# A change to a kernel

A Trainium2 kernel in raw Bass. Each change is traced through the code before it is run; then its result is given, and at the end why.

## The inputs

From the reference program:

~~~python
D_MODEL = 1024
BATCH = 1
SEQ = 256
DEPTH = 1
PLE_DIM = 256
MIX_WIDTH = D_MODEL
HG_WIDTH = D_MODEL // 2
HG_HEADS = 4
HG_DK = HG_WIDTH // HG_HEADS
HG_DV = HG_WIDTH // HG_HEADS
HG_CHUNK = 64
SB_WIDTH = MIX_WIDTH - HG_WIDTH
SB_HEADS = 8
SB_DH = SB_WIDTH // SB_HEADS
SB_BLOCK = 128
D_FF = -(-8 * D_MODEL // (3 * 256)) * 256
IN_COLS = 4 * HG_WIDTH + 3 * SB_WIDTH
EPS = 1e-6
D_MIX = D_MODEL
D_LRU = D_MIX // 2
LRU_HEADS = 8
LRU_HEAD_DIM = D_LRU // LRU_HEADS
CONV_WIDTH = 4
LRU_C = 8.0
D_GLA = D_MIX - D_LRU
GLA_HEADS = 4
GLA_DV = D_GLA // GLA_HEADS
GLA_DK = GLA_DV // 2
GLA_GATE_RANK = 16
GLA_GATE_NORM = 16.0
GLA_CHUNK = 64
N_GROUPS = 4
EXPERTS_PER_GROUP = 8
N_EXPERTS = N_GROUPS * EXPERTS_PER_GROUP
TOP_K = 2
D_EXPERT = D_MODEL // 2
MOE_BLOCK = 256
D_IN_PROJ = 2 * D_LRU + 2 * GLA_HEADS * GLA_DK + 2 * D_GLA + GLA_GATE_RANK
_drawn_inputs = setup_inputs
def setup_inputs(seed=0):
    out = dict(first_inputs(seed))
    for name, value in second_inputs(seed + 1).items():
        if name != "x":
            out[name + "_2"] = value
    return out
def setup_inputs(seed=0):
    import zlib
    import numpy as np
    out = dict(_drawn_inputs(seed))
    spreads = {}
    factors = {'conv_b_2': 3.393,
     'lru_br_2': 23.312,
     'lru_bi_2': 7.56,
     'gla_ba_2': 8.0,
     'b_coarse_2': 28.581,
     'b_fine_2': 8.0}
    for name, (base, spread) in spreads.items():
        noise = np.random.default_rng([zlib.crc32(name.encode()), seed]).standard_normal(out[name].shape)
        drawn = base * np.exp(spread * noise) if base else spread * noise
        out[name] = __import__('jax').numpy.asarray(drawn.astype(out[name].dtype))
    for name, factor in factors.items():
        out[name] = (out[name] * factor).astype(out[name].dtype)
    return out
~~~

## The kernel

This version passes the check below. Parts that the changes do not touch are left out, as marked.

~~~python
from contextlib import ExitStack
import concourse.bass as bass
from concourse import mybir
F32 = mybir.dt.float32
F32R = mybir.dt.float32r
I32 = mybir.dt.int32
U32 = mybir.dt.uint32
ALU = mybir.AluOpType
ACT = mybir.ActivationFunctionType
AX = mybir.AxisListType
P = 128
EPS = 1e-6
# ... lines 13 to 15 left out
def build_program(nc, d, out):
    T, D = d["x"].shape[1:]
    KT = D // P
    TT = T // P
    D_FF = d["w_down"].shape[1]
    IN1 = d["w_in"].shape[2]
# ... lines 22 to 24 left out
    HT = HW // P
# ... lines 26 to 35 left out
    NE, _, DE = d["w_gate_2"].shape[1:]
# ... lines 37 to 40 left out
    WIN = 32
# ... lines 42 to 44 left out
    CH = 2048
    assert (T, D, DE, NE) == (256, 1024, 512, 32) and HW == 512
    ctx = ExitStack()
    with ctx:
# ... lines 49 to 59 stand in the diff
            sqs += sq_pairs
            outs += out_tiles
        for layers in ((("proj1", IN1 // 512), ("proj2", IN2 // 512)),
# ... lines 63 to 72 left out
        done = 0
        for layer, n in (("wout1", 6), ("ffn", KT), ("pgate", 4), ("proj2", KT), ("wout2", 4)):
# ... lines 75 to 83 stand in the diff
        shared["yp_lo"] = ("yp_lo", 1)
        levels = 8
        for engine, steps in (
# ... lines 87 to 94 left out
                           ("e21_ready", 1), ("xs_out", 8), ("fin_sc", 2))),
# ... lines 96 to 102 stand in the diff
                           ("a2_ready", 1), ("lru_m", 1), ("u_ready", 1), ("lru_h", 4),
# ... lines 104 to 107 left out
                           ("perm_set", 2), ("fin_copy", 1), ("fin_sq", 2), ("fin_bias", 1), ("fin_mul", 4))),
# ... lines 109 to 116 stand in the diff
                          ("crow_done", 1), ("lg_done", 1), ("rank_done", 1), ("xs_done", 8),
                          ("comb_done", 1)))):
            done = 0
# ... lines 120 to 123 left out
        def sem(name):
            name, _ = shared.get(name, (name, 0))
            if name not in sems:
                sems[name] = ctx.enter_context(nc.semaphore(name))
            return sems[name]
        def with_float32r(name, shape):
            at = -(-nc.sbuf_base // 32) * 32
            plain = sb(name, shape)
            return plain, nc.alloc_sbuf_tensor_at(name + "_r", shape, F32R, offset=at)
        Wlo, Wlo_r = with_float32r("Wlo", [P, 6 * CH])
        Whi, Whi_r = with_float32r("Whi", [P, 6 * CH])
        slot = [Wlo[:, i * CH:(i + 1) * CH] for i in range(6)]
# ... lines 136 to 142 stand in the diff
                                          offset=nc.sbuf_base - KT * T * 4)
        hT = sb("hT", [P, KT * T])
        mixin = sb("mixin", [P, KT * T])
        G4 = sb("G4", [P, HT * T])
        T4, T4_r = with_float32r("T4", [P, HT * T])
        V4 = sb("V4", [P, TT * HW])
        SV4 = sb("SV4", [P, TT * HW])
        S4 = sb("S4", [P, HT * T])
        SX2 = sb("SX2", [P, HT * P])
        rms = sb("rms", [P, HT * T])
        uT = R24[:, 0:KT * T]
        sq = R24[:, KT * T:2 * KT * T]
        xk = R24[:, 2 * KT * T:3 * KT * T]
        mixT = Whi[:, 5 * CH:6 * CH]
        zb = Whi[:, 0:3072]
        lb_ = Whi[:, 3072:6144]
        ident = sb("ident", [P, P])
# ... lines 160 to 175 left out
        small = sb("small", [P, 64])
# ... lines 177 to 181 left out
        VO, at = {}, 0
# ... lines 183 to 186 left out
        def v(name, k=0):
            return vec[:, VO[name] + k:VO[name] + k + 1]
        bank = [ctx.enter_context(nc.psum_tensor(f"bank{i}", [P, 512], F32)) for i in range(4)]
        acc = ctx.enter_context(nc.psum_tensor("acc", [P, 4, 512], F32))
        bank += [acc[:, i, :] for i in range(4)]
        def tile(region, k, n=1):
            return region[:, k * T:(k + n) * T]
        def half(region, k, t):
            return region[:, k * T + t * P:k * T + (t + 1) * P]
# ... lines 196 to 206 left out
        def upto(name, value=1):
            _, before = shared.get(name, (name, 0))
            return sem(name), value + before
        def signal_free(e, engine):
            for name in FREE[engine]:
# ... lines 212 to 218 stand in the diff
        PROJ2_ORDER = (0, 1, 4, 5, 6, 7, 2, 3, 8, 9)
        IN2_FULL = IN2 // 256 * 256
        HALF = CH // 2
        def sp_load(sp, layer, i, j):
            name, w, _, sl = layer[:4]
            sp.dma_start(slot[sl[j]].rearrange("p (k n) -> p k n", k=KT),
                         w.rearrange("(k p) n -> p k n", p=P)[:, :, bass.ds(i * 512 + j * 256, 256)]
                         ).then_inc(sem(f"{name}_full{j}"), 16)
# ... lines 227 to 246 left out
        def act_hi(act, layer, i, j):
            name, sl, parts = layer[0], layer[3], layer[4]
            act.wait_ge(*upto(f"{name}_full{j}", i * 16 + 16))
            for h in range(2):
                c = slice(h * HALF, (h + 1) * HALF)
                act.activation(slot_r[parts[2 * j]][:, c], slot[sl[j]][:, c], ACT.Copy
                               ).then_inc(sem(f"{name}_hi{j}"), 1)
        def dve_lo(dve, layer, i, j):
            name, sl, parts = layer[0], layer[3], layer[4]
            for h in range(2):
                c = slice(h * HALF, (h + 1) * HALF)
                dve.wait_ge(*upto(f"{name}_hi{j}", i * 2 + (h + 1)))
                dve.tensor_tensor(slot_r[parts[2 * j + 1]][:, c], slot[sl[j]][:, c],
                                  slot_r[parts[2 * j]][:, c].bitcast(F32), ALU.subtract
                                  ).then_inc(sem(f"{name}_lo{j}"), 1)
        def act_first(act, layer):
            for j in range(2):
                act_hi(act, layer, 0, j)
        def dve_first(dve, layer):
            for j in range(2):
                dve_lo(dve, layer, 0, j)
# ... lines 268 to 284 left out
        def act_source(act, name, src, at, ready):
            for b in range(4):
                ready(b)
                act.activation(tile(R24_r[:, at[0]:at[0] + KT * T], 2 * b, 2), tile(src, 2 * b, 2),
                               ACT.Copy).then_inc(sem(f"{name}_src_hi"), 1)
# ... lines 290 to 296 left out
        def pe_chunk(pe, b, parts, at, name, ready=None, between=None):
# ... lines 298 to 331 left out
        def rms_of(name):
            at = {"nsb": T, "npost": 2 * T, "nfpost": 2 * T}.get(name, 0)
            return rms[:, at:at + T]
        def act_square(act, name, b, src, dst):
            act.activation(tile(dst, 2 * b, 2), src, ACT.Square).then_inc(sem(f"{name}_sq"), 1)
# ... lines 337 to 355 left out
        NORM_BANK = {"npost": 6, "nffn": 7, "nfpost": 7, "nmix2": 7}
        BAND = T // 4
        def token_rms(name):
            at = 2 * T + BAND * tuple(NORM_BANK).index(name)
            return rms[:, at:at + BAND]
        def token_ss(name):
# ... lines 362 to 367 stand in the diff
            for k in range(KT):
                if k % 2 == 0:
                    pe.wait_ge(*upto(f"{name}_sq", k // 2 + 1))
                for g in range(4):
                    mm = pe.matmul(token_ss(name)[g * 32:(g + 1) * 32, :], ones[:, 0:32],
                                   tile(squares, k)[:, g * BAND:(g + 1) * BAND],
                                   start=(k == 0), stop=(k == KT - 1))
            mm.then_inc(sem(f"{name}_ss"), 1)
        def pe_token_row(pe, name):
            pe.wait_ge(*upto(f"{name}_rinv"))
            for g in range(4):
# ... lines 379 to 384 stand in the diff
        def dve_token_rinv(dve, name):
            dve.wait_ge(*upto(f"{name}_rms"))
            dve.reciprocal(token_rms(name), token_rms(name)).then_inc(sem(f"{name}_rinv"), 1)
        def dve_rinv(dve, name):
            dve.wait_ge(*upto(f"{name}_rms"))
            dve.reciprocal(rms_of(name), rms_of(name)).then_inc(sem(f"{name}_rinv"), 1)
        def dve_norm(dve, name, src, gain, dst, n):
            dve_rinv(dve, name)
            dve.wait_ge(*upto(f"{name}_rinv"))
            for k in range(n):
# ... lines 395 to 400 stand in the diff
        og_sq = projR[:, 0:HT * T]
        og_rms, og_scale = rms[:, 0:T], acc[:, :, 0:T]
        pick = ntri_ge
# ... lines 404 to 464 left out
        sil, hid = V4[2 * WIN:P, 0:256], V4[2 * WIN:P, 256:512]
# ... lines 466 to 512 left out
        NF = D_FF // 256
        ada_w = d["w_ada_2"][0].rearrange("(k p) n -> p k n", p=P)
        ADA_B = 6 * D // CH
# ... lines 516 to 520 left out
        ADA_REST = [(b, k) for k in range(KT) for b in range(1, ADA_B)]
# ... lines 522 to 532 left out
        def _(sp):
# ... lines 534 to 552 left out
            for j in range(2):
                sp.wait_ge(*upto(f"proj1_lo{j}", IN1 // 512 * 2))
# ... lines 555 to 559 left out
            def ada_rest(m):
                b, k = ADA_REST[m]
                if m >= 2:
                    sp.wait_ge(*upto("ada_mac", m - 1))
                sp.dma_start(ada_raw[m % 2], ada_w[:, k, b * CH:(b + 1) * CH]
# ... lines 565 to 576 stand in the diff
                if i:
                    sp.wait_ge(*upto("down_lo", i))
                sp.dma_start(slot[4].rearrange("p (k n) -> p k n", k=2),
                             ffn_d[:, bass.ds(i * 2, 2), :]).then_inc(sem("down_full"), 16)
# ... lines 581 to 590 left out
            for i in range(NF - 1):
                if 2 <= 2 * i < len(ADA_REST):
# ... lines 593 to 603 stand in the diff
                         ).then_inc(sem("pproj_full"), 16)
# ... lines 605 to 612 stand in the diff
                for r in range(2):
# ... lines 614 to 619 left out
            for c in range(4):
# ... lines 621 to 626 stand in the diff
                row = slot[9][j * 32:j * 32 + 1, (b - 1) * 512:b * 512]
# ... lines 628 to 850 left out
        def _(act):
# ... lines 852 to 926 left out
                    act.activation(lb_[:, part], zb[:, part], ACT.Abs).then_inc(sem("sp"), 1)
# ... lines 928 to 933 left out
                                       ).then_inc(sem("sp"), 1)
# ... lines 935 to 940 left out
                                       ).then_inc(sem("sp"), 1)
# ... lines 942 to 946 left out
            for li in range(len(ALL_LEVELS) - 1):
                L = ALL_LEVELS[li]
# ... lines 949 to 973 left out
            for b in range(2):
                act.wait_ge(*upto("ohg_done", b + 1))
# ... lines 976 to 980 left out
            for b in range(2):
                act.wait_ge(*upto("osb_done", b + 1))
                for m in range(2):
                    k = 2 * b + m
                    act.activation(tile(R24_r, HT + k), bank[2 + b][:, m * T:(m + 1) * T], ACT.Copy,
                                   scale=v("sb_out_norm", k)).then_inc(sem("wout1_src_hi"), 1)
            for b in range(2):
                act.wait_ge(*upto("wout1_src_lo", 4 + 2 * b))
# ... lines 989 to 998 stand in the diff
# ... lines 999 to 1007 left out
            for b in range(4):
                act.wait_ge(*upto("h1_ready", b + 1))
                for k in range(2 * b, 2 * b + 2):
                    act.activation(tile(R24_r[:, SRC_HI[0]:SRC_HI[0] + KT * T], k), tile(hT, k), ACT.Copy,
                                   scale=v("ffn_pre_norm", k)).then_inc(sem("ffn_src_hi"), 1)
# ... lines 1013 to 1050 stand in the diff
            pp_out(2)
            def gate_out(i, j):
                act.activation(tile(mixT, 4 * i + 2 * j, 2), bank[pgate[5][j]][:, :], ACT.Sigmoid
                               ).then_inc(sem(f"pgate_out{j}"), 1)
            for j in range(2):
# ... lines 1056 to 1058 left out
                if j == 0:
                    act.wait_ge(*upto("pp_done", 2))
# ... lines 1061 to 1067 left out
                act_square(act, "nmix2", b, tile(hT, 2 * b, 2), xk)
            act.wait_ge(*upto("pgate_done1", 2))
            gate_out(1, 1)
            def shift(name, mod_tile):
                for k in range(KT):
                    act.wait_ge(*upto(f"{name}_out", k + 1))
                    act.activation(tile(uT, k), tile(uT, k), ACT.Identity,
                                   bias=modT[:, mod_tile + k:mod_tile + k + 1]
# ... lines 1076 to 1078 left out
            act_square(act, "nmix2", 3, tile(hT, 6, 2), xk)
            act.wait_ge(*upto("nmix2_ss"))
            act_token_root(act, "nmix2", token_ss("nmix2"))
            for k in range(KT):
# ... lines 1083 to 1088 stand in the diff
            def proj2_out(c):
                i, j = divmod(c, 2)
                at, func = PROJ2_ORDER[c], ACT.Silu if PROJ2_ORDER[c] >= 8 else ACT.Copy
# ... lines 1092 to 1103 left out
            act.activation(glr[:, :], bank[4][0:GATE_RANK, 0:T], ACT.Copy).then_inc(sem("glr_out"), 1)
# ... lines 1105 to 1181 left out
                act_square(act, "nffn2", b, tile(hT, 2 * b, 2), xk)
# ... lines 1183 to 1215 left out
                    def gate(w):
                        act.wait_ge(*upto("gu_done", before + (1 if w is None else w + 1)))
                        act.activation(sil, gu_bank(w)[0:2 * WIN, 0:256], ACT.Silu
                                       ).then_inc(sem("sil"), 1)
# ... lines 1220 to 1256 left out
        def _(pe):
# ... lines 1258 to 1395 left out
                    mm.then_inc(sem("ohg_done"), 1)
# ... lines 1397 to 1406 left out
                    mm.then_inc(sem("osb_done"), 1)
            pe_norm(pe, "nhg", HT, xk, bank[7][:, 0:T])
            def wout1_chunk(i, j, first=False):
# ... lines 1410 to 1413 left out
                for part in range(2):
# ... lines 1415 to 1424 left out
                    if part == 0 and i == 1 and j == 1:
                        mm.then_inc(sem("mix_first"), 1)
# ... lines 1427 to 1439 left out
            pe_token_row(pe, "npost")
# ... lines 1441 to 1491 stand in the diff
                        mm = pe.matmul(bank[PP_BANKS[b]][:, m * T:(m + 1) * T],
                                       slot[5][:, k * D + (2 * b + m) * P:k * D + (2 * b + m + 1) * P],
                                       tile(pT, k), start=(k == 0), stop=(k == PLE // P - 1))
# ... lines 1495 to 1507 stand in the diff
                pe.wait_ge(*upto(f"pgate_lo{j}", i * 2 + 2))
# ... lines 1509 to 1513 left out
            pp(3).then_inc(sem("pp_done"), 1)
# ... lines 1515 to 1517 left out
            pe.wait_ge(*upto("ada_mac", len(ADA_REST)))
            for b in range(1, ADA_B):
                pe.wait_ge(*upto(f"pgate_out{b - 1}", 2))
                for j in range(4):
                    mm = pe.matmul(bank[ADA_BANK[b]][32 * j:32 * j + 32, :], ones[:, 0:32],
                                   ada_sum[b][:, j * 512:(j + 1) * 512], start=True, stop=True,
                                   skip_group_check=True)
# ... lines 1525 to 1755 left out
                        mm.then_inc(sem("gu_done"), 1)
# ... lines 1757 to 1774 left out
                        mm.then_inc(sem("yw_done"), 1)
# ... lines 1776 to 1790 left out
        def _(dve):
# ... lines 1792 to 1800 left out
                        op0=ALU.mult, op1=ALU.subtract).then_inc(sem("x_lo"), 1)
# ... lines 1802 to 1878 left out
            def grow(li):
                L = ALL_LEVELS[li]
# ... lines 1881 to 1899 left out
            def collect(n, b0, mask):
# ... lines 1901 to 1903 left out
                for b in range(2):
# ... lines 1905 to 1908 left out
                    else:
                        L = LEVELS[mask]
# ... lines 1911 to 1956 left out
            def per_token(ap):
                return ap.rearrange("p (n t) -> p n t", t=T)
            def rinv_of(name):
                return rms_of(name).unsqueeze(1).to_broadcast([P, 2, T])
# ... lines 1961 to 1970 left out
            for b in range(2):
                dve.wait_ge(*upto("wout1_src_hi", 4 + 2 * b))
                for m in range(2):
                    k = 2 * b + m
                    dve.scalar_tensor_tensor(
                        out=tile(R24_r[:, KT * T:2 * KT * T], HT + k), in0=bank[2 + b][:, m * T:(m + 1) * T],
                        scalar=v("sb_out_norm", k), in1=tile(R24_r, HT + k).bitcast(F32),
                        op0=ALU.mult, op1=ALU.subtract).then_inc(sem("wout1_src_lo"), 1)
            def lo(raw, hi, dst, name, count):
                dve.wait_ge(*upto(f"{name}_hi", count))
                dve.tensor_tensor(dst, raw, hi.bitcast(F32), ALU.subtract
                                  ).then_inc(sem(f"{name}_lo"), 1)
            def mix_out(c):
                i, j = divmod(c, 2)
                dve.wait_ge(*upto("mix_first") if c == 3 else upto(f"wout1_done{j}", i + 1))
# ... lines 1986 to 1996 left out
# ... lines 1997 to 2008 stand in the diff
            dve.wait_ge(*upto("npost_bc"))
            def staged(first, second):
# ... lines 2011 to 2017 left out
            def h1(b):
# ... lines 2019 to 2023 left out
                dve.tensor_tensor(tile(hT, 2 * b, 2), tile(hT, 2 * b, 2), tile(mixT, 2 * b, 2), ALU.add
                                  ).then_inc(sem("h1_ready"), 1)
            src_hi, src_lo = (R24_r[:, a:a + KT * T] for a in SRC_HI)
            def ffn_source(b):
                for k in range(2 * b, 2 * b + 2):
                    dve.wait_ge(*upto("ffn_src_hi", k + 1))
                    dve.scalar_tensor_tensor(out=tile(src_lo, k), in0=tile(hT, k),
# ... lines 2031 to 2049 stand in the diff
                dve.wait_ge(*upto(f"ada_raw{m % 2}", 16 * (m // 2 + 1)))
                if k == 0:
                    ins = dve.tensor_scalar(total, raw, c, None, ALU.mult)
                else:
                    dve.wait_ge(*upto("ada_mac", m - 1))
                    ins = dve.scalar_tensor_tensor(out=total, in0=raw, scalar=c, in1=total,
# ... lines 2056 to 2083 stand in the diff
                                         op0=ALU.add, op1=ALU.mult).then_inc(sem(ready), 1)
# ... lines 2085 to 2090 left out
            dve.tensor_tensor(lru[:, HT:2 * HT], lru[:, HT:2 * HT], lru[:, 0:HT], ALU.subtract
                              ).then_inc(sem("lam_v"), 1)
# ... lines 2093 to 2127 stand in the diff
                dve.tensor_tensor(tile(mixT, 2 * b, 2), tile(mixT, 2 * b, 2), tile(xk, 2 * b, 2),
# ... lines 2129 to 2491 left out
                                          ).then_inc(sem("hid"), 1)
# ... lines 2493 to 2581 left out
~~~

## The check

Each version is built for the chip and then run in the instruction-level simulator with its race detector on. The run must end, and the outputs must be finite and agree with the reference within bounds. A version can fail by a data race, a semaphore race, a deadlock, NaN or inf, wrong values, a read of memory that it has not written, or a refusal by the build. The simulator fills memory that was never written with NaN and refuses most reads of bytes that still belong to an earlier tile.

## Change 1, to the kernel above

~~~diff
--- before.py
+++ after.py
@@ -49,11 +49,13 @@
         def sb(name, shape, dt=F32):
             return ctx.enter_context(nc.sbuf_tensor(name, shape, dt))
         shared, sqs, outs = {}, 0, 0
-        for n, (norm, sq_pairs, out_tiles) in enumerate((
+        parts = {"ss": 0, "rms": 0, "rinv": 0}
+        for norm, sq_pairs, out_tiles in (
                 ("n1", 0, 0), ("nhg", 2, 0), ("nsb", 2, 0), ("npost", 4, KT), ("nffn", 4, 0),
-                ("nfpost", 4, KT), ("nmix2", 4, KT), ("nffn2", 4, KT))):
-            for part in ("ss", "rms", "rinv"):
-                shared[f"{norm}_{part}"] = (f"norm_{part}", n)
+                ("nfpost", 2, 2), ("nmix2", 4, KT), ("nffn2", 4, KT)):
+            for part in parts:
+                shared[f"{norm}_{part}"] = (f"norm_{part}", parts[part])
+                parts[part] += 1 if norm != "nfpost" else 0 if part == "ss" else TT
             if sq_pairs:
                 shared[f"{norm}_sq"] = ("norm_sq", sqs)
             shared[f"{norm}_out"] = ("norm_out", outs)
@@ -75,9 +77,9 @@
             for part in ("hi", "lo"):
                 shared[f"{layer}_src_{part}"] = (f"src_{part}", done)
             done += n
-        FREE = {"act": ["proj1_out0", "proj1_out1", "wout1_out0", "wout1_out1", "gate_scaled"],
+        FREE = {"act": ["proj1_out0", "proj1_out1", "wout1_out0", "wout1_out1"],
                 "dve": ["hid_ready"],
-                "pe": ["down_done", "gu_done", "yw_done"]}
+                "pe": ["down_done", "tr_done", "gu_done", "yw_done"]}
         for names in FREE.values():
             for name in names:
                 shared.setdefault(name, (name, 1))
@@ -96,7 +98,7 @@
                 ("dve_a", (("x_lo", 8), ("lbd_ready", 1), ("csil_ready", 1), ("crep_ready", 8), ("f_ready", 4),
                            ("q_ready", 1), ("k_ready", 4), ("hgate_ready", 4), ("z_out", 8),
                            ("sx_ready", 8), ("hg_mul", 2), ("mix_out", 4),
-                           ("h1_ready", 4), ("up_first", 1), ("r_sq", 1), ("ffn_row", 1), ("yss", 1), ("h2_ready", 4),
+                           ("h1_ready", 4), ("ffn_col", 1), ("q_col", 3), ("y_tok", 1), ("h2_ready", 8),
                            ("h3_ready", 4))),
                 ("dve_b", (("gs_ready", 1), ("lam_v", 3), ("conv0", 8), ("gs2_ready", 1), ("conv1", 8), ("ls_ready", 1),
                            ("b64_ready", 8), ("b256_ready", 2), ("la_ready", 4), ("gi_ready", 1),
@@ -109,8 +111,8 @@
                 ("pool_a", (("lv_zero", 1),)),
                 ("pe_a", (("gT_done", 1), ("xT_done", 4), ("vT_done", 1), ("pT_done", 1), ("vtok_done", 4), ("z_done", 8),
                           ("lv_done", levels + 1), ("sx_done", 8),
-                          ("ohg_done", 2), ("osb_done", 2), ("mix_first", 1), ("npost_bc", 1), ("nffn_bc", 1),
-                          ("pp_first", 1), ("y_done", 4), ("pp_second", 1), ("nfpost_bc", 1), ("pp_done", 2),
+                          ("ohg_done", 2), ("osb_done", 2), ("mix_first", 1), ("npost_bc", 1), ("nffn_col", 1),
+                          ("pp_first", 1), ("y_done", TT), ("pp_second", 1), ("yT_done", 4), ("pp_done", 2),
                           ("nmix2_bc", 1))),
                 ("pe_b", (("glr_done", 1), ("ga_done", 1), ("lgate_done", 2), ("gl_done", 6),
                           ("gv_done", 2), ("og_done", 2), ("og_ss", 1), ("og_rows", 1),
@@ -136,7 +138,8 @@
         slot += [Whi[:, i * CH:(i + 1) * CH] for i in range(6)]
         slot_r = [Wlo_r[:, i * CH:(i + 1) * CH] for i in range(6)]
         slot_r += [Whi_r[:, i * CH:(i + 1) * CH] for i in range(6)]
-        projR = sb("projR", [P, (IN1 // P) * T])
+        projR, projR_r = with_float32r("projR", [P, (IN1 // P) * T])
+        slot_r.append(projR_r[:, 0:CH])
         xs_low = projR
         R24, R24_r = with_float32r("R24", [P, 3 * KT * T])
         w3_gate = nc.alloc_sbuf_tensor_at("w3_gate", [P, 2 * KT * T], F32,
@@ -212,7 +215,7 @@
                 e.drain().then_inc(sem(name), 1)
         SRC_LO, SRC_HI = (0, KT * T), (KT * T, 2 * KT * T)
         proj1 = ("proj1", d["w_in"][0], IN1 // 256, (0, 1), (6, 7, 8, 9), (0, 1), SRC_LO)
-        wout1 = ("wout1", d["w_out"][0], D // 256, (2, 3), (4, 5, 9, 10), None, SRC_LO)
+        wout1 = ("wout1", d["w_out"][0], D // 256, (2, 3), (4, 5, 10, 12), None, SRC_LO)
         pgate = ("pgate", d["ple_gate"][0], D // 256, (2, 3), (6, 7, 8, 9), (2, 3), SRC_LO)
         proj2 = ("proj2", d["w_in_2"][0], IN2 // 256, (0, 1), (10, 4, 6, 7), (0, 1), SRC_HI)
         wout2 = ("wout2", d["w_out_2"][0], D // 256, (2, 3), (5, 8, 9, 11), (2, 3), SRC_LO)
@@ -362,6 +365,8 @@
             return bank[NORM_BANK[name]][:, T:T + BAND]
         def token_row(name):
             return acc[:, :, T + BAND:T + 2 * BAND]
+        def token_col(name):
+            return bank[NORM_BANK[name]][:, T + BAND:T + BAND + TT]
         def banded(ap):
             return ap.rearrange("p (g n) -> p g n", g=4)
         def pe_token_norm(pe, name, squares):
@@ -379,6 +384,12 @@
                 mm = pe.matmul(token_row(name)[:, g, :], pick[g * 32:(g + 1) * 32, :],
                                token_rms(name)[g * 32:(g + 1) * 32, :], start=True, stop=True)
             mm.then_inc(sem(f"{name}_bc"), 1)
+        def pe_token_col(pe, name):
+            pe.wait_ge(*upto(f"{name}_rinv"))
+            for g in range(2):
+                mm = pe.matmul(token_col(name)[g * BAND:(g + 1) * BAND, :], token_rms(name),
+                               ident[:, 32 * g::BAND], start=True, stop=True)
+            mm.then_inc(sem(f"{name}_col"), 1)
         def act_token_root(act, name, src):
             act.activation(token_rms(name), src, ACT.Sqrt, bias=epsc[:, :], scale=1.0 / D
                            ).then_inc(sem(f"{name}_rms"), 1)
@@ -395,6 +406,20 @@
                 dve.scalar_tensor_tensor(out=tile(dst, k), in0=tile(src, k), scalar=gain(k),
                                          in1=rms_of(name), op0=ALU.mult, op1=ALU.mult
                                          ).then_inc(sem(f"{name}_out"), 1)
+        r_col, q_col, y_ss, y_f = (small[:, 32 + i * TT:32 + (i + 1) * TT] for i in range(4))
+        GU_RAW = {"gate": slot[0], "up": slot[1]}
+        GU_HI, GU_LO = (Whi_r[:, a * CH:(a + 2) * CH] for a in (0, 2))
+        def gu_raw(name, h):
+            return GU_RAW[name][:, h * HALF:(h + 1) * HALF].rearrange("p (k n) -> p k n", n=256)
+        def gu_part(part, name, h):
+            at = ("gate", "up").index(name) * 256
+            return part[:, h * CH:(h + 1) * CH].rearrange("p (k n) -> p k n", n=512)[:, :, at:at + 256]
+        y_tok = mixT
+        YT_BANKS = (2, 3, 4, 5)
+        def y_banks(t, h=0, n=2):
+            return acc[:, 2 * t + h:2 * t + h + n, :]
+        def y_part(t, h=0, n=2):
+            return y_tok[:, t * D + h * 512:t * D + (h + n) * 512].rearrange("p (g n) -> p g n", g=n)
         XC = V4[:, :]
         A8 = mixin[:, HT * T:2 * HT * T]
         gel, th = mixin[:, 0:HT * T], projR[:, 0:HT * T]
@@ -565,12 +590,12 @@
                              ).then_inc(sem(f"ada_raw{m % 2}"), 16)
             def ffn_load_gate(i):
                 if i:
-                    sp.wait_ge(*upto("gate_lo", i))
+                    sp.wait_ge(*upto("gate_lo", 2 * i))
                 sp.dma_start(slot[0].rearrange("p (k n) -> p k n", k=KT),
                              ffn_g[:, :, bass.ds(i * 256, 256)]).then_inc(sem("gate_full"), 16)
             def ffn_load_up(i):
                 if i:
-                    sp.wait_ge(*upto("up_lo", i))
+                    sp.wait_ge(*upto("up_lo", 2 * i))
                 sp.dma_start(slot[1].rearrange("p (k n) -> p k n", k=KT),
                              ffn_g[:, :, bass.ds(i * 256 + D_FF, 256)]).then_inc(sem("up_full"), 16)
             def ffn_load_down(i):
@@ -593,11 +618,10 @@
                     ada_rest(2 * i)
                 if i + 2 < NF:
                     ffn_load_gate(i + 2)
+                    ffn_load_up(i + 2)
                 if 2 <= 2 * i < len(ADA_REST):
                     ada_rest(2 * i + 1)
                 ffn_load_down(i + 1)
-                if i + 2 < NF:
-                    ffn_load_up(i + 2)
             sp.wait_ge(*upto("ada_mac", len(ADA_REST)))
             sp.dma_start(slot[5].rearrange("p (k n) -> p k n", k=PLE // P),
                          d["ple_proj"][0].rearrange("(k p) n -> p k n", p=P)
@@ -605,8 +629,8 @@
             sp.wait_ge(*upto("wout1_lo0", 4))
             sp.wait_ge(*upto("wout1_lo1", 4))
             sp_dense(sp, pgate)
-            sp.wait_ge(*upto("gate_lo", NF))
-            sp.wait_ge(*upto("up_lo", NF))
+            sp.wait_ge(*upto("gate_lo", 2 * NF))
+            sp.wait_ge(*upto("up_lo", 2 * NF))
             sp.wait_ge(*upto("bd_zero", 2))
             for dst, w in ((wrb, "lru_wr_2"), (wib, "lru_wi_2")):
                 wv = d[w][0].rearrange("(n two) i j -> two i n j", two=2)
@@ -621,6 +645,7 @@
                 proj2_load(sp, c)
             sp.wait_ge(*upto("pgate_lo0", 4))
             sp.wait_ge(*upto("pgate_lo1", 4))
+            sp.wait_ge(*upto("pgate_done1", 2))
             sp_first(sp, wout2)
             sp.wait_ge(*upto("ada_row", ADA_B))
             for n, (b, j) in enumerate(((1, 2), (1, 3), (2, 0), (2, 1))):
@@ -989,10 +1014,13 @@
                 act_square(act, "nsb", b, bank[2 + b][:, :], xk[:, HT * T:])
             root_table(act)
             act_root(act, "nhg", bank[7][:, 0:T], HW)
-            act.wait_ge(*upto("gate_full", 16))
-            act.activation(slot_r[6], slot[0], ACT.Copy).then_inc(sem("gate_hi"), 1)
-            act.wait_ge(*upto("up_full", 16))
-            act.activation(slot_r[8], slot[1], ACT.Copy).then_inc(sem("up_hi"), 1)
+            def gate_up_hi(i, h):
+                for name in ("gate", "up"):
+                    act.wait_ge(*upto(f"{name}_full", i * 16 + 16))
+                    act.activation(gu_part(GU_HI, name, h), gu_raw(name, h), ACT.Copy
+                                   ).then_inc(sem(f"{name}_hi"), 1)
+            gate_up_hi(0, 0)
+            gate_up_hi(0, 1)
             for j in range(2):
                 act.wait_ge(*upto(f"wout1_done{j}", 1))
                 act_hi(act, wout1, 1, j)
@@ -1013,38 +1041,56 @@
                 act_square(act, "nffn", b, tile(hT, 2 * b, 2), uT)
             act.wait_ge(*upto("nffn_ss"))
             act_token_root(act, "nffn", token_ss("nffn"))
-            def ffn_parts(i, last):
-                act.wait_ge(*upto("gate_done", i + 1))
+            def ffn_parts(i, banks=(0, 1), between=None, last=False):
                 if not last:
-                    act.wait_ge(*upto("gate_full", i * 16 + 32))
-                    act.activation(slot_r[6], slot[0], ACT.Copy).then_inc(sem("gate_hi"), 1)
-                act.wait_ge(*upto("gate_scaled", i + 1))
-                act.activation(S4[:, 0:512], S4[:, 0:512], ACT.Silu).then_inc(sem("silu_ready"), 1)
-                act.wait_ge(*upto("down_full", i * 16 + 16))
-                act.wait_ge(*upto("down_done", i))
-                act.activation(slot_r[10], slot[4], ACT.Copy).then_inc(sem("down_hi"), 1)
-                act.wait_ge(*upto("hid_ready", i + 1))
-                act.activation(T4_r[:, 0:512], S4[:, 512:1024], ACT.Copy).then_inc(sem("hid_hi"), 1)
+                    act.wait_ge(*upto("gu_part", i * 2 + 1))
+                    gate_up_hi(i + 1, 0)
+                if between:
+                    between()
+                act.wait_ge(*upto("gu_part", i * 2 + 2))
+                act.wait_ge(*upto("hid_ready", i * 2))
+                for t in range(TT):
+                    act.activation(S4[:, t * 256:(t + 1) * 256], bank[banks[t]][:, 0:256], ACT.Silu,
+                                   scale=r_col[:, t:t + 1]).then_inc(sem("silu_ready"), 1)
                 if not last:
-                    act.wait_ge(*upto("up_full", i * 16 + 32))
-                    act.wait_ge(*upto("up_done", i + 1))
-                    act.activation(slot_r[8], slot[1], ACT.Copy).then_inc(sem("up_hi"), 1)
-            with act.Fori(0, NF - 1) as i:
-                ffn_parts(i, False)
-            ffn_parts(NF - 1, True)
-            act_first(act, pgate)
+                    gate_up_hi(i + 1, 1)
+                    act.wait_ge(*upto("down_full", i * 16 + 16))
+                    act.wait_ge(*upto("down_done", i))
+                    act.activation(slot_r[10], slot[4], ACT.Copy).then_inc(sem("down_hi"), 1)
+                else:
+                    act.wait_ge(*upto("down_full", i * 16 + 16))
+                    act.activation(slot_r[8], slot[4], ACT.Copy).then_inc(sem("down_hi"), 1)
+                    act_hi(act, pgate, 0, 0)
+                    act.wait_ge(*upto("down_done", i))
+                act.wait_ge(*upto("tr_done", i + 1))
+                act.activation(T4_r[:, 0:512], bank[2][:, :], ACT.Copy).then_inc(sem("hid_hi"), 1)
+            ffn_parts(0, (2, 3), lambda: act.wait_ge(*upto("ffn_col")))
+            with act.Fori(1, NF - 1) as i:
+                ffn_parts(i)
+            ffn_parts(NF - 1, last=True)
             root_table(act)
             def pp_out(b):
                 act.activation(tile(xk, 2 * b, 2), bank[PP_BANKS[b]][:, :], ACT.Copy
                                ).then_inc(sem("pp_out"), 1)
             act.wait_ge(*upto("pp_first"))
             pp_out(0)
-            for b in range(4):
-                act.wait_ge(*upto("y_done", b + 1))
-                act_square(act, "nfpost", b, bank[2 + b][:, :], uT)
-            act.wait_ge(*upto("yss"))
-            act_token_root(act, "nfpost", token_rms("nfpost"))
-            act_source(act, "pgate", hT, SRC_LO, lambda b: act.wait_ge(*upto("h2_ready", b + 1)))
+            def y_root(t):
+                act.wait_ge(*upto("y_done", t + 1))
+                act.activation(uT[:, t * D:(t + 1) * D].rearrange("p (g n) -> p g n", g=2), y_banks(t),
+                               ACT.Square, accum_out=y_ss[:, t:t + 1]).then_inc(sem("nfpost_sq"), 1)
+                act.wait_ge(*upto("nfpost_sq", t + 1))
+                act.activation(y_f[:, t:t + 1], y_ss[:, t:t + 1], ACT.Sqrt, bias=q_col[:, t:t + 1],
+                               scale=1.0 / D).then_inc(sem("nfpost_rms"), 1)
+                act.wait_ge(*upto("nfpost_rinv", t + 1))
+            act.wait_ge(*upto("q_col", 3))
+            y_root(0)
+            act.activation(y_part(0), y_banks(0), ACT.Copy, scale=y_f[:, 0:1]
+                           ).then_inc(sem("nfpost_out"), 1)
+            y_root(1)
+            act.activation(y_part(1, 0, 1), y_banks(1, 0, 1), ACT.Copy, scale=y_f[:, 1:2]
+                           ).then_inc(sem("nfpost_out"), 1)
+            act_hi(act, pgate, 0, 1)
+            act_source(act, "pgate", hT, SRC_LO, lambda b: act.wait_ge(*upto("h2_ready", 2 * b + 2)))
             act.wait_ge(*upto("pp_second"))
             pp_out(1)
             act.wait_ge(*upto("pp_done", 1))
@@ -1083,6 +1129,7 @@
                 act.wait_ge(*upto("nmix2_out", k + 1))
                 act.activation(tile(R24_r[:, SRC_HI[0]:SRC_HI[0] + KT * T], k), tile(uT, k), ACT.Identity,
                                bias=modT[:, k:k + 1]).then_inc(sem("proj2_src_hi"), 1)
+            act.wait_ge(*upto("pgate_lo1", 4))
             for b in range(1, ADA_B):
                 act.wait_ge(*upto("ada_summed", b))
                 act.activation(mod_row(b), bank[ADA_BANK[b]][:, :], ACT.Copy).then_inc(sem("ada_row"), 1)
@@ -1441,51 +1488,73 @@
             spare(2, 2)
             def ffn_ready(k):
                 pe.wait_ge(*upto("ffn_src_lo", k + 1))
-            def gate(i, ready=None):
-                pe.wait_ge(*upto("gate_lo", i + 1))
-                pe.wait_ge(*upto("gate_scaled", i))
-                pe_chunk(pe, bank[0], (6, 7), SRC_HI, "gate_done", ready)
-            def up(i, between=None, halves=None):
-                if not halves:
-                    pe.wait_ge(*upto("up_lo", i + 1))
-                pe.wait_ge(*upto("hid_ready", i))
-                pe_chunk(pe, bank[1], (8, 9), SRC_HI, "up_done", halves, between)
-            def down(i, first, last):
+            ffn_hi, ffn_lo = (R24_r[:, a:a + KT * T] for a in SRC_HI)
+            def gate_up(i, banks, free=None, ready=None, between=None):
+                for h in range(2):
+                    pe.wait_ge(*upto("gate_lo", i * 2 + (h + 1)))
+                    pe.wait_ge(*upto("up_lo", i * 2 + (h + 1)))
+                    if h == 0 and free is not None:
+                        pe.wait_ge(*upto("hid_ready", free))
+                    if h == 1 and between:
+                        between()
+                    for k in range(4 * h, 4 * h + 4):
+                        if ready:
+                            ready(k)
+                        w_hi, w_lo = (part[:, k * 512:(k + 1) * 512] for part in (GU_HI, GU_LO))
+                        for t in range(TT):
+                            o = bank[banks[t]][:, :]
+                            x_hi, x_lo = (half(x, k, t) for x in (ffn_hi, ffn_lo))
+                            pe.matmul(o, x_hi, w_hi, start=(k == 0), stop=False)
+                            pe.matmul(o, x_hi, w_lo, start=False, stop=False)
+                            mm = pe.matmul(o, x_lo, w_hi, start=False, stop=(k == KT - 1))
+                    mm.then_inc(sem("gu_part"), 1)
+            def hid_transposes(i):
+                pe.wait_ge(*upto("hid_ready", i * 2 + 2))
+                if not (isinstance(i, int) and i == 0):
+                    pe.wait_ge(*upto("hid_lo", i))
+                for f in range(2):
+                    for t in range(TT):
+                        at = 512 + t * 256 + f * P
+                        mm = pe.transpose(bank[2][:, f * T + t * P:f * T + (t + 1) * P], S4[:, at:at + P],
+                                          ident[:, :])
+                mm.then_inc(sem("tr_done"), 1)
+            def down(i, parts=(10, 11), first=False, last=False):
                 pe.wait_ge(*upto("down_lo", i + 1))
                 pe.wait_ge(*upto("hid_lo", i + 1))
-                for k in range(2):
-                    x_hi, x_lo = T4_r[:, k * T:(k + 1) * T], T4_r[:, 512 + k * T:512 + (k + 1) * T]
-                    for m in range(KT):
-                        o = bank[2 + m // 2][:, (m % 2) * T:(m % 2 + 1) * T]
-                        c = slice(k * D + m * P, k * D + (m + 1) * P)
-                        pe.matmul(o, slot_r[10][:, c], x_hi,
-                                  start=(first and k == 0 and m % 2 == 0), stop=False,
+                w_hi, w_lo = (slot_r[p] for p in parts)
+                def products(t, k):
+                    x_hi, x_lo = (T4_r[:, a + k * T + t * P:a + k * T + (t + 1) * P] for a in (0, 512))
+                    for h in range(2):
+                        o = acc[:, 2 * t + h, :]
+                        c = slice(k * D + h * 512, k * D + (h + 1) * 512)
+                        pe.matmul(o, x_hi, w_hi[:, c], start=(first and k == 0), stop=False,
                                   skip_group_check=True)
-                        pe.matmul(o, slot_r[10][:, c], x_lo, start=False, stop=False,
-                                  skip_group_check=True)
-                        mm = pe.matmul(o, slot_r[11][:, c], x_hi, start=False,
-                                       stop=(last and k == 1), skip_group_check=True)
-                        if last and k == 1 and m % 2 == 1:
-                            mm.then_inc(sem("y_done"), 1)
-                if not last:
+                        pe.matmul(o, x_hi, w_lo[:, c], start=False, stop=False, skip_group_check=True)
+                        mm = pe.matmul(o, x_lo, w_hi[:, c], start=False, stop=(last and k == 1),
+                                       skip_group_check=True)
+                    return mm
+                if last:
+                    for t in range(TT):
+                        for k in range(2):
+                            mm = products(t, k)
+                        mm.then_inc(sem("y_done"), 1)
+                else:
+                    for k in range(2):
+                        for t in range(TT):
+                            mm = products(t, k)
                     mm.then_inc(sem("down_done"), 1)
+            gate_up(0, (2, 3), ready=ffn_ready)
+            pe_token_norm(pe, "nffn", uT)
             pe.wait_ge(*upto("wout1_out0", 2))
             pe.wait_ge(*upto("wout1_out1", 2))
-            gate(0, ffn_ready)
-            pe_token_norm(pe, "nffn", uT)
-            def up_halves(k):
-                if k == 0:
-                    pe.wait_ge(*upto("up_first"))
-                if k == HT:
-                    pe.wait_ge(*upto("up_lo", 1))
-            up(0, lambda: pe_token_row(pe, "nffn"), up_halves)
-            gate(1)
-            down(0, True, False)
-            up(1)
+            gate_up(1, (0, 1), ready=lambda k: pe_token_col(pe, "nffn") if k == 2 else None,
+                    between=lambda: hid_transposes(0))
+            down(0, first=True)
+            hid_transposes(1)
             with pe.Fori(1, NF - 1) as i:
-                gate(i + 1)
-                down(i, False, False)
-                up(i + 1)
+                gate_up(i + 1, (0, 1), free=i * 2 + 2)
+                down(i)
+                hid_transposes(i + 1)
             def pp(b):
                 for m in range(2):
                     for k in range(PLE // P):
@@ -1495,13 +1564,22 @@
                 return mm
             pe.wait_ge(*upto("pproj_full", 16))
             pe.wait_ge(*upto("pT_ready"))
-            pe.wait_ge(*upto("hid_ready", NF))
+            pe.wait_ge(*upto("hid_ready", 2 * NF))
             pp(0).then_inc(sem("pp_first"), 1)
-            down(NF - 1, False, True)
-            pe_token_norm(pe, "nfpost", uT)
+            down(NF - 1, (8, 9), last=True)
+            def y_transposes(t):
+                for k in range(KT):
+                    at = (k % 2) * T + t * P
+                    mm = pe.transpose(bank[YT_BANKS[k // 2]][:, at:at + P],
+                                      y_tok[:, t * D + k * P:t * D + (k + 1) * P], ident[:, :])
+                    if t == TT - 1 and k % 2 == 1:
+                        mm.then_inc(sem("yT_done"), 1)
+            pe.wait_ge(*upto("nfpost_out", 1))
+            y_transposes(0)
             pp(1).then_inc(sem("pp_second"), 1)
-            pe.wait_ge(*upto("nfpost_out", KT))
-            pe_token_row(pe, "nfpost")
+            pe.wait_ge(*upto("nfpost_out", 2))
+            pe.wait_ge(*upto("y_tok"))
+            y_transposes(1)
             pe.wait_ge(*upto("pp_out", 1))
             pp(2).then_inc(sem("pp_done"), 1)
             def pgate_chunk(i, j, ready=None):
@@ -1997,12 +2075,20 @@
                 dve.tensor_tensor(tile(mixT, 2 * c, 2), tile(mixT, 2 * c, 2), T4[:, 0:512], ALU.add
                                   ).then_inc(sem("mix_out"), 1)
             dve_rinv(dve, "nhg")
-            lo(slot[0], slot_r[6], slot_r[7], "gate", 1)
+            def gate_up_lo(name, i, h):
+                dve.wait_ge(*upto(f"{name}_hi", 2 * i + h + 1))
+                dve.tensor_tensor(gu_part(GU_LO, name, h), gu_raw(name, h),
+                                  gu_part(GU_HI, name, h).bitcast(F32), ALU.subtract
+                                  ).then_inc(sem(f"{name}_lo"), 1)
+            gate_up_lo("gate", 0, 0)
+            gate_up_lo("gate", 0, 1)
             dve_lo(dve, wout1, 1, 0)
             dve_rinv(dve, "nsb")
             dve.wait_ge(*upto("nsb_rinv"))
             mix_out(0)
             dve_lo(dve, wout1, 1, 1)
+            gate_up_lo("up", 0, 0)
+            gate_up_lo("up", 0, 1)
             for c in range(1, 4):
                 mix_out(c)
             dve_token_rinv(dve, "npost")
@@ -2031,19 +2117,17 @@
                                              scalar=v("ffn_pre_norm", k), in1=tile(src_hi, k).bitcast(F32),
                                              op0=ALU.mult, op1=ALU.subtract).then_inc(sem("ffn_src_lo"), 1)
             staged(h1, ffn_source)
-            dve.wait_ge(*upto("up_hi", 1))
-            for h, done in enumerate(("up_first", "up_lo")):
-                c = slice(h * HALF, (h + 1) * HALF)
-                dve.tensor_tensor(slot_r[9][:, c], slot[1][:, c], slot_r[8][:, c].bitcast(F32), ALU.subtract
-                                  ).then_inc(sem(done), 1)
             dve_token_rinv(dve, "nffn")
-            dve.wait_ge(*upto("nffn_rinv"))
-            ffn_rr = rms[:, T:T + BAND]
-            dve.tensor_tensor(ffn_rr, token_rms("nffn"), token_rms("nffn"), ALU.mult).then_inc(sem("r_sq"), 1)
-            lo(slot[0], slot_r[6], slot_r[7], "gate", 2)
-            dve.wait_ge(*upto("nffn_bc"))
-            dve.tensor_copy(banded(rms_of("nffn")), token_row("nffn")).then_inc(sem("ffn_row"), 1)
-            dve.wait_ge(*upto("ffn_row"))
+            gate_up_lo("gate", 1, 0)
+            gate_up_lo("up", 1, 0)
+            dve.wait_ge(*upto("nffn_col"))
+            dve.tensor_copy(r_col, token_col("nffn")).then_inc(sem("ffn_col"), 1)
+            dve.wait_ge(*upto("ffn_col"))
+            dve.tensor_tensor(q_col, r_col, r_col, ALU.mult).then_inc(sem("q_col"), 1)
+            dve.wait_ge(*upto("q_col", 1))
+            dve.reciprocal(q_col, q_col).then_inc(sem("q_col"), 1)
+            dve.wait_ge(*upto("q_col", 2))
+            dve.tensor_scalar(q_col, q_col, EPS, None, ALU.mult).then_inc(sem("q_col"), 1)
             def ada_mac(m, a, z):
                 b, k = ADA_REST[m]
                 raw, total, c = ada_raw[m % 2][:, a:z], ada_sum[b][:, a:z], csil[:, k:k + 1]
@@ -2056,28 +2140,31 @@
                                                    op0=ALU.mult, op1=ALU.add)
                 if z == CH:
                     ins.then_inc(sem("ada_mac"), 1)
-            def ffn_parts(i, last):
-                dve.wait_ge(*upto("gate_done", i + 1))
-                dve.wait_ge(*upto("hid_ready", i))
-                dve.tensor_tensor(per_token(S4[:, 0:512]), per_token(bank[0][:, :]), rinv_of("nffn"),
-                                  ALU.mult).then_inc(sem("gate_scaled"), 1)
+            def ffn_parts(i, banks=(0, 1), last=False):
                 m = 2 * (i - 1)
-                if 0 <= m < len(ADA_REST):
+                adds = 0 <= m < len(ADA_REST)
+                if i and not last:
+                    gate_up_lo("gate", i + 1, 0)
+                    gate_up_lo("up", i + 1, 0)
+                if adds:
                     ada_mac(m, 0, CH)
-                    ada_mac(m + 1, 0, HALF)
-                if i and not last:
-                    lo(slot[0], slot_r[6], slot_r[7], "gate", i + 2)
-                if 0 <= m < len(ADA_REST):
-                    ada_mac(m + 1, HALF, CH)
-                lo(slot[4], slot_r[10], slot_r[11], "down", i + 1)
-                dve.wait_ge(*upto("silu_ready", i + 1))
-                dve.wait_ge(*upto("up_done", i + 1))
-                dve.tensor_tensor(S4[:, 512:1024], S4[:, 0:512], bank[1][:, :], ALU.mult
-                                  ).then_inc(sem("hid_ready"), 1)
-                dve.wait_ge(*upto("hid_ready", i + 1))
-                lo(S4[:, 512:1024], T4_r[:, 0:512], T4_r[:, 512:1024], "hid", i + 1)
+                if i:
+                    dve.wait_ge(*upto("tr_done", i))
+                for t in range(TT):
+                    dve.wait_ge(*upto("silu_ready", 2 * i + t + 1))
+                    dve.tensor_tensor(S4[:, 512 + t * 256:512 + (t + 1) * 256], S4[:, t * 256:(t + 1) * 256],
+                                      bank[banks[t]][:, 256:512], ALU.mult).then_inc(sem("hid_ready"), 1)
                 if not last:
-                    lo(slot[1], slot_r[8], slot_r[9], "up", i + 2)
+                    gate_up_lo("gate", i + 1, 1)
+                    gate_up_lo("up", i + 1, 1)
+                if adds:
+                    ada_mac(m + 1, 0, CH)
+                if last:
+                    lo(slot[4], slot_r[8], slot_r[9], "down", i + 1)
+                    dve_lo(dve, pgate, 0, 0)
+                else:
+                    lo(slot[4], slot_r[10], slot_r[11], "down", i + 1)
+                lo(bank[2][:, :], T4_r[:, 0:512], T4_r[:, 512:1024], "hid", i + 1)
             def mod_gain(n, name, sc, ready):
                 dve.scalar_tensor_tensor(out=gs[:, n * KT:(n + 1) * KT], in0=modT[:, sc:sc + KT],
                                          scalar=1.0, in1=vec[:, VO[name]:VO[name] + KT],
@@ -2093,35 +2180,30 @@
             dve.wait_ge(*upto("lam_v", 2))
             dve.tensor_scalar(lru[:, 2 * HT:3 * HT], lru[:, HT:2 * HT], LRU_C, None, ALU.mult
                               ).then_inc(sem("lam_v"), 1)
-            for i in range(NF):
-                ffn_parts(i, i == NF - 1)
-            dve_first(dve, pgate)
-            for b in range(4):
-                dve.wait_ge(*upto("nfpost_sq", b + 1))
-                for m in range(2):
-                    k = 2 * b + m
-                    dve.scalar_tensor_tensor(out=tile(mixT, k), in0=bank[2 + b][:, m * T:(m + 1) * T],
-                                             scalar=v("ffn_post_norm", k), in1=rms_of("nffn"),
-                                             op0=ALU.mult, op1=ALU.mult).then_inc(sem("nfpost_out"), 1)
-            dve.wait_ge(*upto("nfpost_ss"))
-            dve.wait_ge(*upto("r_sq"))
-            dve.tensor_tensor(token_rms("nfpost"), token_ss("nfpost"), ffn_rr, ALU.mult).then_inc(sem("yss"), 1)
-            dve_token_rinv(dve, "nfpost")
-            dve.wait_ge(*upto("nfpost_out", KT))
-            dve.wait_ge(*upto("nfpost_bc"))
+            ffn_parts(0, (2, 3))
+            for i in range(1, NF):
+                ffn_parts(i, last=i == NF - 1)
+            def y_inverse(t):
+                dve.wait_ge(*upto("nfpost_rms", t + 1))
+                dve.reciprocal(y_f[:, t:t + 1], y_f[:, t:t + 1]).then_inc(sem("nfpost_rinv"), 1)
+            y_inverse(0)
+            y_inverse(1)
+            dve.wait_ge(*upto("nfpost_rinv", 2))
+            dve.tensor_scalar(y_part(1, 1, 1), y_banks(1, 1, 1), y_f[:, 1:2], None, ALU.mult
+                              ).then_inc(sem("y_tok"), 1)
             def h2(b):
-                pair = tile(mixT, 2 * b, 2).rearrange("p (k g n) -> p k g n", k=2, g=4)
-                dve.tensor_tensor(pair, pair, token_row("nfpost").unsqueeze(1).to_broadcast([P, 2, 4, BAND]),
-                                  ALU.mult).then_inc(sem("h2_part"), 1)
-                dve.wait_ge(*upto("h2_part", b + 1))
-                dve.tensor_tensor(tile(hT, 2 * b, 2), tile(hT, 2 * b, 2), tile(mixT, 2 * b, 2), ALU.add
-                                  ).then_inc(sem("h2_ready"), 1)
+                dve.wait_ge(*upto("yT_done", b + 1))
+                for k in range(2 * b, 2 * b + 2):
+                    dve.scalar_tensor_tensor(out=tile(hT, k), in0=bank[YT_BANKS[b]][:, (k % 2) * T:(k % 2 + 1) * T],
+                                             scalar=v("ffn_post_norm", k), in1=tile(hT, k), op0=ALU.mult,
+                                             op1=ALU.add).then_inc(sem("h2_ready"), 1)
             def pgate_source(b):
                 dve.wait_ge(*upto("pgate_src_hi", b + 1))
                 dve.tensor_tensor(tile(R24_r[:, KT * T:2 * KT * T], 2 * b, 2), tile(hT, 2 * b, 2),
                                   tile(R24_r, 2 * b, 2).bitcast(F32), ALU.subtract
                                   ).then_inc(sem("pgate_src_lo"), 1)
             staged(h2, pgate_source)
+            dve_lo(dve, pgate, 0, 1)
             def h3(b):
                 dve.wait_ge(*upto("pp_out", b + 1))
                 dve.wait_ge(*upto(f"pgate_out{b % 2}", b // 2 + 1))
~~~

### Trace

1. Hunks in order.
- 49: `nfpost` gets 2 sq, 2 out, 0 ss, TT rms/rinv counts.
- 75: FREE drops `gate_scaled`, gains `tr_done`.
- 96, 109: counts `ffn_col`, `q_col` 3, `y_tok`, `h2_ready` 8, `nffn_col`, `y_done` 2, `yT_done` 4.
- 136, 212: `slot_r[12]` is `projR_r[:, 0:CH]`; wout1 parts become (4, 5, 10, 12).
- 362, 379: `token_col` in bank 7, `pe_token_col`.
- 395: `r_col`, `q_col`, `y_ss`, `y_f` in `small[:, 32:40]`; `GU_HI` slots 6-7, `GU_LO` slots 8-9; `y_tok = mixT`.
- 565 to 621: SP waits doubled; new wait `pgate_done1`.
- 989, 1013, 1083: ACT `gate_up_hi`, `ffn_parts`, `y_root`, wait `pgate_lo1`.
- 1441, 1495: PE `gate_up`, `hid_transposes` (bank 2), `down` (acc), `y_transposes` (banks 2-5).
- 1997 to 2093: DVE `gate_up_lo`, `ffn_parts`, `y_inverse`, `h2`, moved `dve_lo(pgate, 0, 1)`.

2. Constants. D_FF = 11·256, so NF = 11; TT = 2; ADA_B = 3; `ADA_REST` has 16 entries, so `adds` holds for i = 1..8. FREE names carry offset 1. `gu_part` rises 2 per chunk, `gate_hi`, `up_hi`, `gate_lo`, `up_lo` 2 each, ending at 22 = `2 * NF`.

3. Trip 0, any cycle? PE `gate_up(0)` needs `gate_lo`, `up_lo` 1 and 2, which DVE gives before `staged(h1, ffn_source)`. It gives `gu_part` 1, 2. ACT after the nffn root waits `gu_part` 1, runs `gate_up_hi(1, 0)`, waits `ffn_col`. DVE runs rinv, `gate_up_lo(.., 1, 0)` (hi 3), waits `nffn_col`. PE `gate_up(1)` h = 0 needs lo 3, signals `nffn_col` at k = 2. At h = 1 it needs lo 4 and `hid_ready` 2; ACT gives silu 1, 2 and hi 4, DVE gives hid 2 and lo 4. The chain runs forward. SP's `ffn_load_gate(1)` waits `gate_lo` 2, already given.

4. Middle trip i = 5. PE `gate_up(6)` waits lo 13 and `hid_ready` 12. ACT `ffn_parts(5)` waits `gu_part` 11, gives hi 13, silu 11, 12, hi 14, then waits `down_done` 5 (from `down(4)`), `tr_done` 6 (from the end of PE trip 4). DVE gives lo 13, hid 11, 12, lo 14, `down_lo` 6, `hid_lo` 6. But `hid_transposes(5)` at the end of PE trip 4 waits `hid_ready` 12 and `hid_lo` 5, both given before DVE needs `hid_hi` 6. SP order gate(7), up(7) waits lo 14; `ada_rest(11)` waits `ada_mac` 10, given in DVE's trip 5 after lo 14; `down_full` for trip 5 was issued one SP trip earlier. No cycle forms.

5. Overwrites in the loop. `GU_HI` half h is rewritten after `gu_part` 2i+h+1, the last of PE's reads; `GU_LO` follows through `{name}_hi`. S4[:, 0:512] is rewritten after `hid_ready` 2i; S4[:, 512:] after `tr_done` i. T4_r hi follows `down_done` i. Bank 2 in `hid_transposes(0)` follows `hid_ready` 2, later ones `hid_lo` i. On banks 0, 1 DVE reads tile t after `silu_ready` 2i+t+1, while ACT is on the other bank. On bank 2 the DVE `lo` waits `hid_hi`. Each reuse has its wait.

6. Early banks. `gate_up(0, (2, 3))` now precedes the waits `wout1_out0/1` 2. The wout1 banks and `mix_out` body are left out; `ffn_ready(0)` puts the first matmul after `h1`, hence after `mix_out` 4. `down(0, first=True)` clears banks 4-7: bank 7's `token_col` was copied before `ffn_col`, which precedes silu, `hid_lo` 1 and `down(0)`; bank 6's npost row was consumed in `h1`. That closes.

7. `pe_token_col` values. `token_rms` is [128, 64], band g on partitions 32g..32g+31. `ident[:, 32*g::64]` picks columns (0, 64) or (32, 96). Output partition g·64+n, column t is `token_rms[32g + 64t, n]`, token (g + 2t)·64 + n = 128t + 64g + n. Correct; output starts at partitions 0 and 64. The `start` at k = 2 is in bank 7, not the open banks 0, 1.

8. Scale algebra. hid = silu(r·g)·u omits one r, so y_true = r·y. r·y / sqrt(r²·mean + EPS) = y / sqrt(mean + EPS/r²); `q_col` = EPS/r² is that bias. Layouts: `gu_part` puts k' at k'·512 + at within half h, matching `part[:, k * 512:(k + 1) * 512]`. The transposes leave [feature f, token] at f·T + t·P, as `T4_r` is read. Values agree.

9. Last trip. ACT writes `slot_r[8]` after `gu_part` 22, so `GU_LO` is finished; `act_hi(pgate, 0, 0)` writes slot 6, also free. `dve_lo(pgate, 0, 0)` writes slot 7. `act_hi(pgate, 0, 1)` writes slot 8 after `y_done` 2; the moved DVE lo writes slot 9 after `pgate_hi1`. The raw pgate load waits only `ada_mac` 16 and wout1, so no cycle. `y_tok` is slot 11, last read by `down(9)`, before `y_done`.

10. Tail, acc banks 4-7. `y_root(0)` reads banks 4, 5 after `y_done` 1 while PE writes 6, 7. ACT's copy of `y_banks(0)` signals `nfpost_out` 1; `y_transposes(0)` writes banks 2-5 only after it, and bank 2 was last read before `hid_lo` 11. Bank 3 is untouched since trip 0. ACT reads bank 6 and DVE bank 7 together, different banks; ACT's Square of both finished before `nfpost_rinv` 2. `yT_done` b+1 rides the last write to its bank, and the Trainium skill, "TensorE: Matmul & The Clock Gate", states that matmuls complete in program order. Transposes clear written-bits only, and nothing accumulates there.

11. Does a `pp` collide? `pp(0)` runs after `hid_ready` 22 with acc open; `pp(1)` runs between the transposes. `PP_BANKS` is left out. Before the change banks 2-5 held y through `pp(0)` and `pp(1)`; bank 7 held the nfpost sum at `pp(1)`. If `PP_BANKS[1]` were 6 or 7 it would meet ACT's reads in `y_root(1)`; the printed wait `pp_out` 1 before `pp(2)` shows only that `pp(2)` reuses the bank of `pp(0)`. The printed lines do not decide it.

12. `accum_out=y_ss` is written by the Square and read after `nfpost_sq`, so no unwritten read. The Square overwrites `uT`, slot of nffn squares, read by PE long before. `act_source(pgate)` rewrites the same bytes after `h2_ready`. Other users of `small[:, 32:40]` and of `projR[:, 0:CH]` during wout1 are left out.

13. Shared semaphores. On `pe_a` the order is `nffn_col`, `pp_first`, `y_done` 2, `pp_second`, `yT_done` 4, `pp_done`, as PE issues them. On `dve_a`: `ffn_col`, `q_col` 3, `y_tok`, `h2_ready` 8, matching DVE. `norm_out` for nfpost is raised twice, both by ACT; `norm_rms` and `norm_rinv` twice each; `norm_ss` not at all, with offset 0 added. `h2_part` is no longer raised.

14. Removed waits. `gate_scaled`, `gate_done`, `up_done`, `r_sq`, `yss` go with their producers. The two added waits are `pgate_done1` 2 before wout2's load into slots 2, 3 and `pgate_lo1` 4 before `mod_row`. Early `gate_up_hi(0, ·)` writes slots 6, 7 and DVE slots 8, 9, which wout1 no longer uses as parts.

15. Weighing. No fault certain on every schedule appears in the printed lines. Possible ones are races at `PP_BANKS[1]`, `slot_r[12]` or `small`, all decided by omitted lines. The riskiest new access is `y_transposes(0)` writing banks 4, 5 over y, closed by `pe.wait_ge(*upto("nfpost_out", 1))`. The version is expected to pass, with a data race as the likeliest alternative.

Verdict before the run: it passes the check (chance of passing: 62 in 100).

### Result

The version passed the check. It also gave the right result on a Trainium2 chip.

## Why change 1 passed

A near version failed with a data race:

~~~text
PsumBankConflict: PSUM bank conflict (core 0): PE WRITE(acc) and the earlier PE WRITE(acc) both use PSUM bank 7, partitions 0-31, and nothing orders them: the earlier instruction is PE instruction #1239 and engine PE is only synchronized with PE instructions through #1226. PSUM collision: two Tensor Engine matmuls from different row tiles (stationary operands at SBUF partitions 0 and 64, tiling mode 32x64) write the same PSUM bank quadrant (partitions 0-63 and 0-63) without ordering. The PE array runs different row tiles of one tiling mode concurrently; on trn2 this is NRT error 1004 (PSUM_COLLISION) at 4 or more fp32 columns per matmul and silently wrong sums at 1-2 columns.
[cut]
~~~

From that version to this one:

~~~diff
--- before.py
+++ after.py
@@ -387,9 +387,7 @@
         def pe_token_col(pe, name):
             pe.wait_ge(*upto(f"{name}_rinv"))
-            for g in range(4):
-                at = (g % 2) * BAND
-                mm = pe.matmul(token_col(name)[at:at + BAND, g // 2:g // 2 + 1],
-                               token_rms(name)[g * 32:(g + 1) * 32, :], pick[g * 32:(g + 1) * 32, 0:1],
-                               start=True, stop=True)
+            for g in range(2):
+                mm = pe.matmul(token_col(name)[g * BAND:(g + 1) * BAND, :], token_rms(name),
+                               ident[:, 32 * g::BAND], start=True, stop=True)
             mm.then_inc(sem(f"{name}_col"), 1)
         def act_token_root(act, name, src):
~~~

The riskiest place is `pe_token_col`, which turns the banded `token_rms` into one column per token tile in bank 7.

In the near version each matmul took `token_rms(name)[g * 32:(g + 1) * 32, :]` as stationary operand: 32 rows by 64 columns, the message's "tiling mode 32x64". With `at = (g % 2) * BAND`, g = 0 (SBUF partition 0) and g = 2 (partition 64) both wrote bank 7, partitions 0-63, with no wait between them. It is the only pair in this loop with stationary operands at partitions 0 and 64 and outputs on partitions 0-63, as the message reports. By the same count g = 1 and 3 share partitions 64-127 (not reported).

The rule is in the message and in the Trainium skill, "PSUM — Partial Sum Buffer": different row tiles of one tiling mode may not write one bank quadrant at once, even in different columns, and at 1-2 fp32 columns the sums are silently wrong. These matmuls wrote one column each.

This version passes all of `token_rms(name)`, 128 rows from partition 0, and `ident[:, 32 * g::BAND]` selects the bands. There is one row tile, and the outputs `[g * BAND:(g + 1) * BAND, :]` lie in disjoint quadrants. `pe_token_row` keeps four row tiles but writes `token_row(name)[:, g, :]`, one bank of `acc` each.

The trace in hindsight. The forecast was right. The reasons missed the closest risk: step 7 checked values, start partitions and written-bits of `pe_token_col`, never row tiles sharing bank 7, and step 15 named `y_transposes(0)` as riskiest.

Step 11: "bank 7 held the nfpost sum at `pp(1)`" holds; no correction.

Step 13: "`norm_ss` not at all, with offset 0 added" holds.

Step 12: "read by PE long before" holds, via `nffn_ss`.

Step 6 is false in one clause: "bank 6's npost row". Bank 6 holds the npost sum (`token_ss`); `token_row` is `acc[:, :, T + BAND:T + 2 * BAND]` and lies in all four banks 4-7. The other steps hold as far as the printed lines go. Steps 6, 11 and 12 rested on left-out lines: the wout1 banks, `PP_BANKS`, other users of `small` and `projR`. The simulator pass with the race detector clears these for the check; the chip run separately gave right values.

To carry over. When a change adds matmuls whose operands are 32-partition slices starting at different SBUF partitions, list the bank and quadrants each one writes. Two row tiles of one tiling mode that share a bank quadrant need a wait or an explicit drain between them, separate banks or quadrants, or operands that make them one row tile as here, even when their columns differ.
